# A change to a kernel

A Trainium2 kernel in raw Bass. Each change is traced through the code before it is run; then its result is given, and at the end why.

## The inputs

From the reference program:

~~~python
D_MODEL = 1024
BATCH = 1
SEQ = 256
DEPTH = 4
DEC_BATCH = 8
DEC_SEQ = 8
PAST_LEN = 2048
PAGE_SIZE = 128
N_MIXERS = 4
EPS = 1e-6
CHUNK = 128
D_A = D_MODEL
A_GROUPS = 8
A_GDIM = D_A // A_GROUPS
POOL_WINDOWS = (2, 4, 8, 16)
POOL_GROUPS = len(POOL_WINDOWS)
POOL_GDIM = D_MODEL // POOL_GROUPS
POOL_BUF = max(POOL_WINDOWS) - 1
D_C = D_MODEL
CONV_WIDTH = 31
CONV_BUF = CONV_WIDTH - 1
GDN_HEADS = 8
GDN_DK = 128
GDN_DV = 128
GDN_CONV = 4
GDN_BUF = GDN_CONV - 1
GDN_QKV = GDN_HEADS * (2 * GDN_DK + GDN_DV)
GDN_CHUNK = 64
D_FF = 2816
FFN_CONV = 3
FFN_BUF = FFN_CONV - 1
N_A = (DEPTH + 3) // 4
N_B = (DEPTH + 2) // 4
N_C = (DEPTH + 1) // 4
N_D = DEPTH // 4
kernel_name = 'hybrid_chunkmlp_pool_conformer_gdn_step'
F32 = jnp.float32
~~~

The reference program's inputs, by name, type and shape:

~~~text
x_prompt: float32 [1, 256, 1024]
x_sample: float32 [8, 8, 1024]
state_pool: float32 [1, 8, 15, 1024]
state_conv: float32 [1, 8, 30, 1024]
state_gdn_conv: float32 [1, 8, 3, 3072]
state_gdn_S: float32 [1, 8, 8, 128, 128]
state_ffn_conv: float32 [4, 8, 2, 2816]
norm_mix_g: float32 [4, 1024]
norm_ffn_g: float32 [4, 1024]
norm_final_g: float32 [1024]
a_w_in: float32 [1, 1024, 2048]
a_b_in: float32 [1, 2048]
a_ln_g: float32 [1, 1024]
a_ln_b: float32 [1, 1024]
a_w_s: float32 [1, 8, 128, 128]
a_b_s: float32 [1, 8, 128]
a_w_out: float32 [1, 1024, 1024]
b_w_grp: float32 [1, 4, 256, 256]
b_scale: float32 [1, 1024]
c_w_pw1: float32 [1, 1024, 2048]
c_b_pw1: float32 [1, 2048]
c_w_dw: float32 [1, 31, 1024]
c_b_dw: float32 [1, 1024]
c_ln_g: float32 [1, 1024]
c_ln_b: float32 [1, 1024]
c_w_pw2: float32 [1, 1024, 1024]
c_b_pw2: float32 [1, 1024]
d_w_qkv: float32 [1, 1024, 3072]
d_w_conv: float32 [1, 4, 3072]
d_w_ab: float32 [1, 1024, 16]
d_dt_bias: float32 [1, 8]
d_a_log: float32 [1, 8]
d_w_g: float32 [1, 1024, 1024]
d_o_norm_g: float32 [1, 128]
d_w_out: float32 [1, 1024, 1024]
f_w_up: float32 [4, 1024, 5632]
f_w_dw: float32 [4, 3, 2816]
f_b_dw: float32 [4, 2816]
f_w_down: float32 [4, 2816, 1024]
~~~

## The kernel

This version passes the check below. Parts that the changes do not touch are left out, as marked.

~~~python
from contextlib import ExitStack
import concourse.bass as bass
from concourse import mybir
F32 = mybir.dt.float32
F32R = mybir.dt.float32r
ACT = mybir.ActivationFunctionType
ALU = mybir.AluOpType
P = 128
D = 1024
KT = D // P
SEQ, NB, DEC = 256, 8, 8
NT = SEQ + NB * DEC
# ... lines 13 to 19 left out
CONVW = 31
# ... lines 21 to 27 left out
TW = 3 * P
# ... lines 29 to 65 left out
def htile(layer, ffn):
    return layer * (KT + FT) + (KT if ffn else 0)
def padded_at(h):
    return h + SEQ
class Steps:
    def __init__(self, eng, sem):
        self.eng, self.sem, self.n, self.off = eng, sem, 0, 0
    def mark(self, ins):
        ins.then_inc(self.sem, 1)
        self.n += 1
    def wait(self, but=0):
        self.eng.wait_ge(self.sem, self.off + (self.n - but))
# ... lines 78 to 86 left out
def trunk_kernel(nc, t, out, layers=DEPTH):
    ctx = ExitStack()
    with ctx:
        def sb(name, shape, dt=F32):
            return ctx.enter_context(nc.sbuf_tensor(name, shape, dt))
        def sem(name):
            return ctx.enter_context(nc.semaphore(name))
        bank = [ctx.enter_context(nc.psum_tensor(f"bank{i}", [P, 512], F32)) for i in range(8)]
# ... lines 95 to 113 left out
        R = sb("R", [P, NT])
        sd = sb("sd", [P, NT])
        ssq = sb("ssq", [P, NT])
        sq = [sb(f"sq{i}", [P, TW]) for i in range(2)]
        hbuf = [sb(f"hbuf{i}", [P, NT]) for i in range(2)]
# ... lines 119 to 125 left out
        ones = sb("ones", [P, P])
        ident = sb("ident", [P, P])
# ... lines 128 to 137 left out
        h_mid, h_hi, h_ready = sem("h_mid"), sem("h_hi"), sem("h_ready")
# ... lines 139 to 165 left out
        vp_ready, og_ready, nd_ready = sem("vp_ready"), sem("og_ready"), sem("nd_ready")
# ... lines 167 to 173 left out
        qt_ready = sem("qt_ready")
        kv_scaled, tt_ready, t_turned, t_ready = sem("kv_scaled"), sem("tt_ready"), sem("t_turned"), sem("t_ready")
        masks_turned, masks_ready = sem("masks_turned"), sem("masks_ready")
        l_ready, lv_ready, bt_done, tm_ready = sem("l_ready"), sem("lv_ready"), sem("bt_done"), sem("tm_ready")
        lt_done, b_ready, tb_done, inv_ready = sem("lt_done"), sem("b_ready"), sem("tb_done"), sem("inv_ready")
        w_done, u_done, w_ready = sem("w_done"), sem("u_done"), sem("w_ready")
        sv_done, vs_ready, vs_turned, vns_ready = sem("sv_done"), sem("vs_ready"), sem("vs_turned"), sem("vns_ready")
# ... lines 181 to 186 stand in the diff
            at = COL[name] + i if isinstance(i, int) else i + COL[name]
            return par[:, at:at + 1] if isinstance(at, int) else par[:, bass.ds(at, 1)]
        def tile_of(buf, m, width=NT):
            return buf[:, m * width:(m + 1) * width] if isinstance(m, int) else buf[:, bass.ds(m * width, width)]
# ... lines 191 to 194 left out
        def in_pad(ap, h, first, n):
            at = padded_at(h)
            return ap[:, at:at + NB * (h + DEC)].rearrange("p (b t) -> p b t", b=NB)[:, :, first:first + n]
# ... lines 198 to 256 left out
        LT, TT, kw = two(TW), two(TW), two(TW)
# ... lines 258 to 262 left out
        dc = place(8)
        rqb, rkb, gcb = ([raw[2 + x][:, NT * i:NT * (i + 1)] for x in range(2)] for i in range(3))
        beb = [a[:, :] for a in tmp]
        Tm = [bx[x][:, 0:TW] for x in range(2)]
# ... lines 267 to 271 left out
        LV = [[Gl_free[:, TW * i:TW * (i + 1)] for i in (x, 2 + x)]
              + [Gl_free[:, 4 * TW + 2 * P * i:4 * TW + 2 * P * (i + 1)] for i in (x, 2 + x)]
              + [Gf[:, 2 * NT + 2 * P * x:2 * NT + 2 * P * (x + 1)]] for x in range(2)]
        ftq = [stat[:, 0:QW], mixb[1][:, 0:QW]]
        AB, XG, G1, RW, RN = kh[0], kh[1], LT[0], LT[1], TT[0]
        gT, KD = TT[1], kw[0]
        rnc = kw[1][:, 0:48]
        d_out_banks = [bank[0], bank[1], bank[4], bank[5], bank[0], bank[1], bank[2], bank[3]]
        zeroed = [a[:, NT:TW] for a in (kh + vf)] + VN + [G1, RW, sq[0][:, NT:TW], sq[1][:, NT:TW]] \
# ... lines 281 to 286 stand in the diff
        C_BETA, C_GC, C_KDEC, C_EG, C_BEG = (HEADS * i for i in range(5))
        def tile3(ap):
            return ap.rearrange("p (n t) -> p n t", n=3)
        def bcast(ap, n, w):
            return ap.rearrange("p (n t) -> p n t", n=1).to_broadcast([P, n, w])
        def sampled(ap, n=DEC):
# ... lines 293 to 299 stand in the diff
        LAST = START[phases[-1][0], phases[-1][1]] + phases[-1][2]
        @block.sync
        def _(sp):
            def load_x(i):
                a, z = XPARTS[i][0] * NT, XPARTS[i][1] * NT
                sp.dma_start(X[:, a:z], t["x"][:, a:z]).then_inc(x_in[i], 16)
            def load(name, l, b, k):
                u = b * 4 + (START[name, l] + k)
                if not isinstance(u, int) or u >= SLOTS:
# ... lines 309 to 315 left out
                if name == "f_down":
                    a, z = PARTS[k][0] * P, PARTS[k][1] * P
                    src = arr[b, :, a:z] if isinstance(b, int) else \
                        arr[bass.ds(b, 1), :, a:z].rearrange("a p n -> (a p) n")
                else:
                    z, a = arr.shape[-1], 0
                    src = arr[b * 4 + k, :, :] if isinstance(b, int) else \
                        arr[bass.ds(b * 4 + k, 1), :, :].rearrange("a p n -> (a p) n")
                sp.dma_start(raw[k][:, 0:z - a], src).then_inc(raw_full[k], 16)
# ... lines 325 to 359 left out
            def gdn_state_loads(b):
                for x in range(2):
                    h = b * 2 + x
                    if isinstance(b, int):
                        src = t["d_S"][h]
                    else:
                        sp.wait_ge(stored, b * 64 + 16 * 18)
                        sp.wait_ge(par_in, 16)
                        src = t["d_S"][bass.ds(h, 1), :, :].rearrange("a p n -> (a p) n")
                    sp.dma_start(SS[x], src).then_inc(states_in[x], 16)
            for name, l, n, w in phases:
                first = 0
                if name == "a_in":
# ... lines 373 to 384 left out
                    first = 2
# ... lines 386 to 402 left out
                if name == "d_qk":
                    first = 1
# ... lines 405 to 420 left out
                if name == "d_out":
# ... lines 422 to 427 left out
                    first = 1
# ... lines 429 to 476 left out
        def _(pool):
            pool.memset(ones[:, :], 1.0).then_inc(consts, 1)
            pool.memset(eps[:, :], EPS).then_inc(consts, 1)
            pool.memset(ident[:, :], 0.0).then_inc(consts, 1)
# ... lines 481 to 485 left out
            def split_lo(u, k, w):
# ... lines 487 to 490 left out
                pool.tensor_tensor(wlo[k][:, 0:half], raw[k][:, 0:half], whi[k][:, 0:half].bitcast(F32),
                                   ALU.subtract).then_inc(half_ready, 1)
                pool.tensor_tensor(wlo[k][:, half:w], raw[k][:, half:w], whi[k][:, half:w].bitcast(F32),
                                   ALU.subtract).then_inc(lo_ready, 1)
# ... lines 495 to 530 left out
            def head_lo(h):
                for x in range(2):
                    pool.wait_ge(h_hi, h + (htile(3, False) + x + 1))
                    pool.tensor_tensor(tile_of(Hl, h + x), hbuf[x][:, :], tile_of(Hh, h + x).bitcast(F32),
                                       ALU.subtract).then_inc(h_ready, 1)
# ... lines 536 to 542 stand in the diff
                for x in range(2):
                    h = b * 2 + x
                    pool.wait_ge(kq_ready, h + 1)
                    pool.wait_ge(eg_ready, h + 1)
                    pool.tensor_tensor(WQ[x][:, 0:NT], qh[x][:, 0:NT], eg[x][:, :], ALU.mult).then_inc(qe_ready, 1)
                if isinstance(b, int) and b == 0:
# ... lines 549 to 560 left out
                else:
                    scaled_keys(b + 1)
                    for x in range(2):
                        h = b * 2 + x
                        pool.wait_ge(nd_ready, h + 1)
                        pool.tensor_tensor(dec[x][:, 0:NT], mstrict[:, 0:NT], ndif[x], ALU.subtract).then_inc(diff_ready, 1)
                        pool.wait_ge(qt_ready, h + 1)
                        pool.tensor_tensor(deci[x], mincl[:, 0:NT], ndif[x], ALU.subtract).then_inc(diffi_ready, 1)
# ... lines 569 to 581 left out
            def pooling_bands(g):
# ... lines 583 to 587 left out
                G.wait()
# ... lines 589 to 597 left out
                G.wait()
# ... lines 599 to 606 left out
                G.wait()
                G.mark(pool.affine_select(out=n3, in_=n3, compare_op=ALU.is_ge, fill=0.0, base=w - 1,
                                          pattern=[[-DEC, NB], [-1, DEC]], channel_multiplier=1))
                pool.tensor_tensor(x[:, 0:P], x[:, 0:P], ident[:, :], ALU.subtract).then_inc(band_ready, 1)
                pool.tensor_tensor(y, y, ident[:, :], ALU.subtract).then_inc(band_ready, 1)
                G.wait()
                pool.tensor_tensor(n, n, ident[0:64, 0:64], ALU.subtract).then_inc(band_ready, 1)
# ... lines 614 to 631 left out
            for name, l, n, w in phases:
                u0, first = START[name, l], 0
                if name == "a_in":
# ... lines 635 to 638 left out
                    first = 2
# ... lines 640 to 658 left out
                if name == "d_out":
                    first = 1
# ... lines 661 to 702 left out
                if name == "f_up" and l == 1:
# ... lines 704 to 711 left out
                    first = 5
# ... lines 713 to 720 left out
        def _(pe):
# ... lines 722 to 757 left out
            def out_phase(name, l, tiles_of):
                u0, h0 = START[name, l], htile(l, False)
# ... lines 760 to 762 left out
            def down_phase(l):
                u0, h0 = START["f_down", l], htile(l, True)
# ... lines 765 to 912 left out
            if layers > 2:
# ... lines 914 to 958 left out
                u0, h0 = START["c_pw2", 2], htile(2, False)
# ... lines 960 to 967 left out
            if layers > 3:
# ... lines 969 to 1016 left out
                pe.wait_ge(ab_a, COLS_READY)
                for i in range(1, 6):
                    dst = mixb[2][:, (i - 1) * P:i * P] if i < 5 else mixb[0][:, 0:P]
# ... lines 1020 to 1025 stand in the diff
                        return ap[:, c * P:c * P + w]
                    for x in range(2):
                        h, (ba, bb, bc, bd) = b * 2 + x, bank[4 * x:4 * x + 4]
                        if not isinstance(b, int):
# ... lines 1030 to 1035 left out
                                             start=True, stop=True)
                        pe.wait_ge(kq_ready, h + 1)
                        for c in T3:
                            ins = nc.tensor.matmul(T(bb, c, (P, P, 64)[c]), T(kh[x], c), T(qh[x], c, (P, P, 64)[c]),
                                                   start=True, stop=True)
                        ins.then_inc(kk_done, 1)
                        if not isinstance(b, int):
                            pe.wait_ge(osd_ready, b * 2 + (x - 1))
                            pe.wait_ge(og_ready, b * 2 + (x - 1))
                        turn(bc, kh[x])
                        pe.wait_ge(vf_ready, h + 1)
                        turn(bd, vf[x]).then_inc(kv_turned, 1)
                    for x in range(2):
                        pe.wait_ge(tt_ready, b * 2 + (x + 1))
                        turn(bank[4 * x], TT[x]).then_inc(t_turned, 1)
                    def below(lev, x):
                        if lev == 0:
                            pe.wait_ge(t_ready, b * 2 + (x + 1))
                        else:
                            pe.wait_ge(tm_ready, b * 8 + (2 * (lev - 1) + x + 1))
                        pe.wait_ge(lv_ready, b * 10 + (2 * lev + x + 1))
                        for c in range(3 if lev < 2 else 2):
                            ins = nc.tensor.matmul(T(bank[4 * x], c), T(LV[x][lev], c), T(Tm[x], c), start=True, stop=True)
                        ins.then_inc(lt_done, 1)
                    def change(lev, x):
                        pe.wait_ge(b_ready, b * 10 + (2 * lev + x + 1))
                        if lev == 0:
                            pe.wait_ge(vp_ready, b * 2 + (x + 1))
                        else:
                            pe.wait_ge(inv_ready, b * 10 + (2 * (lev - 1) + x + 1))
# ... lines 1066 to 1091 stand in the diff
                        pe.wait_ge(qt_ready, b * 2 + (x + 1))
                        for c in T3:
# ... lines 1094 to 1099 stand in the diff
                        pe.wait_ge(vn_ready, b * 8 + (x + 1))
                        nc.tensor.matmul(bc[:, 0:P], T(kdec[x], 0), T(VN[x], 0), start=True, stop=True).then_inc(su_done, 1)
                        nc.tensor.matmul(bd[:, 0:64], T(VN[x], 0), QT[x][:, 0:64], start=True, stop=True)
                    def samples_by_state(x):
                        h, ba = b * 2 + x, bank[4 * x]
# ... lines 1105 to 1111 left out
                        nc.tensor.matmul(ba[:, 64:P], T(vp[x], 2), TT[x][:, SEQ:NT], start=False, stop=True)\
                            .then_inc(sv_done, 1)
                    def turn_samples(x):
                        nc.tensor.transpose(bank[4 * x][0:64, P:2 * P], vsT[x][:, 64:128], ident[:, :]).then_inc(vs_turned, 1)
                    for c in range(1, CHUNKS):
# ... lines 1117 to 1123 left out
                        for x in range(2):
# ... lines 1125 to 1127 left out
                            pe.wait_ge(s_ready, b * 8 + (2 * (c - 1) + x + 1))
# ... lines 1129 to 1132 left out
                        for x in range(2):
# ... lines 1134 to 1143 left out
                            if c == 3:
                                pe.wait_ge(vns_ready, h + 1)
                                nc.tensor.matmul(bd[:, SEQ:NT], ident[:, :], vsT[x][:, 0:64], start=True, stop=False)
                                nc.tensor.matmul(bd[:, SEQ:NT], VNs[x], QT[x][:, SEQ:NT], start=False, stop=True)\
                                    .then_inc(o_done, 1)
                    for x in range(2):
                        h = b * 2 + x
                        pe.wait_ge(vx_ready, h + 1)
                        nc.tensor.matmul(bank[4 * x][:, :], T(kdec[x], 2)[0:32, :], VX[x][0:32, 0:512], start=True, stop=True)
                        nc.tensor.matmul(bank[4 * x + 1][:, :], T(kdec[x], 2)[32:64, :], VX[x][32:64, 512:1024],
                                         start=True, stop=True).then_inc(sx_done, 1)
# ... lines 1155 to 1162 stand in the diff
                u0, h0 = START["d_out", 3], htile(3, False)
# ... lines 1164 to 1176 stand in the diff
            firsts = (0, P, NT - P)
            for i, a in enumerate(firsts):
                nc.tensor.matmul(stat[:, i:i + 1], ssq[:, a:a + P], ones[:, 0:1], start=i == 0, stop=False)
            pe.wait_ge(sq_ready, KT * (NORMS + 1))
            for i, a in enumerate(firsts):
                ins = nc.tensor.matmul(stat[:, i:i + 1], sq[1][:, a:a + P], ones[:, 0:1], start=False, stop=i == 2)
            ins.then_inc(stat_done, 1)
            pe.wait_ge(end_inverse, 1)
            for i, (a, z) in enumerate(((0, P), (P, 2 * P), (2 * P, NT))):
                ins = nc.tensor.matmul(mixb[0][:, a:z], R[:, i:i + 1].to_broadcast([P, P]), ident[:, a - firsts[i]:z - firsts[i]],
# ... lines 1187 to 1189 left out
        def _(act):
# ... lines 1191 to 1207 left out
            def hidden_hi(t_, kt, i):
                act.wait_ge(h_mid, t_ + 1)
                separate(kt)
                nc.scalar.activation(tile_of(Hh, kt), hbuf[i][:, :], ACT.Copy).then_inc(h_hi, 1)
            def residual(e, m, i, x_ready, value):
# ... lines 1213 to 1216 left out
                if e == 2:
                    nc.scalar.activation(tile_of(Gf, m), tile_of(X, m), ACT.Copy,
                                         scale=col("gain", m + e * KT)).then_inc(g_hi, 1)
                elif e < NORMS:
                    nc.scalar.activation(tile_of(Gh, m), tile_of(X, m), ACT.Copy,
                                         scale=col("gain", m + e * KT)).then_inc(g_hi, 1)
                nc.scalar.activation(sq[i][:, 0:NT], tile_of(X, m), ACT.Square).then_inc(sq_ready, 1)
# ... lines 1224 to 1231 left out
            def gate_hi(t_, kt, i):
                act.wait_ge(h_mid, t_ + 1)
                separate(kt)
                nc.scalar.activation(tile_of(Hh, kt), mixb[i][:, 0:NT], ACT.Copy).then_inc(h_hi, 1)
            def up_body(l, b, first=False, last=False):
                u0, h0 = START["f_up", l], htile(l, True)
# ... lines 1238 to 1296 left out
            def first_hi(m):
# ... lines 1298 to 1300 left out
                nc.scalar.activation(tile_of(Gh, m), tile_of(X, m), ACT.Copy, scale=col("gain", m)).then_inc(g_hi, 1)
            def first_square(m):
                if m >= 2:
                    act.wait_ge(ssq_ready, m - 1)
                nc.scalar.activation(sq[m % 2][:, 0:NT], tile_of(X, m), ACT.Square).then_inc(sq_ready, 1)
# ... lines 1306 to 1331 left out
            def v_affine(g):
                act.wait_ge(vn_done, g + 1)
                v = tile_of(V3, g)
                nc.scalar.activation(v, v, ACT.Identity, scale=col("a_lg", g), bias=col("a_lb", g)).then_inc(v_ready, 1)
# ... lines 1336 to 1342 left out
            def mixed_hi(g):
                act.wait_ge(h_mid, g + 1)
# ... lines 1345 to 1399 left out
            if layers > 2:
                u0 = START["c_pw1", 2]
                for m in range(KT):
# ... lines 1403 to 1419 left out
                    for j in range(ACTTAPS[m]):
                        k = DVETAPS[m] + j
                        nc.scalar.activation(blocks(product_slots(m)[j]), windows(m % 2, k), ACT.Copy,
                                             scale=col("c_dw", m * CONVW + k)).then_inc(prod_ready, 1)
# ... lines 1424 to 1433 left out
                for m in range(KT):
                    h0 = htile(2, False)
                    act.wait_ge(ca_done, m + 1)
                    act.wait_ge(h_ready, h0 + m - 1)
                    nc.scalar.activation(hbuf[m % 2][:, :], tmp[m % 2][:, :], ACT.Silu,
                                         scale=col("c_lg", m), bias=col("c_lb", m)).then_inc(h_mid, 1)
# ... lines 1440 to 1442 left out
            if layers > 3:
# ... lines 1444 to 1447 left out
                def square(n, i):
                    separate(n)
                    nc.scalar.activation(sq[i][:, 0:NT], tile_of(qk, n), ACT.Square).then_inc(l2sq_ready, 1)
# ... lines 1451 to 1509 left out
                nc.scalar.activation(KD[:, 0:NT], KD[:, 0:NT], ACT.Exp, scale=-1.0).then_inc(ab_a, 1)
                nc.scalar.activation(dc[:, 0:1], col("d_al"), ACT.Exp).then_inc(ab_a, 1)
                act.wait_ge(ab_a, 1)
                nc.scalar.activation(KD[:, 0:NT], KD[:, 0:NT], ACT.Ln, bias=ones[:, 0:1]).then_inc(ab_a, 1)
# ... lines 1514 to 1516 left out
                nc.scalar.activation(gT, mixb[2][:, 0:TW], ACT.Copy).then_inc(ab_a, 1)
# ... lines 1518 to 1524 left out
                nc.scalar.activation(rs[:, :, 0], ns[:, :, 0], ACT.Sqrt, scale=float(P), bias=dc[:, 1:2]).then_inc(ab_a, 1)
                nc.scalar.activation(rs[:, :, 1], ns[:, :, 1], ACT.Sqrt, bias=eps[:, 0:1]).then_inc(ab_a, 1)
# ... lines 1527 to 1557 left out
                def gdn_pair(b, last=False):
# ... lines 1559 to 1569 left out
                    for x in range(2):
                        act.wait_ge(t_turned, b * 2 + (x + 1))
                        nc.scalar.activation(Tm[x], bank[4 * x][:, 0:TW], ACT.Copy).then_inc(t_ready, 1)
                    for lev in range(5):
                        w = (3 if lev < 2 else 2) * P
                        for x in range(2):
                            act.wait_ge(lt_done, b * 10 + (2 * lev + x + 1))
                            nc.scalar.activation(Bm[x][:, 0:w], bank[4 * x][:, 0:w], ACT.Copy).then_inc(b_ready, 1)
# ... lines 1578 to 1597 left out
                    if not (isinstance(b, int) and b == 0):
                        for x in range(2):
                            hidden_hi(b * 2 + (htile(3, False) + x - 2), b * 2 + (x - 2), x)
                    for x in range(2):
                        act.wait_ge(o_done, b * 2 + (x + 1))
                        nc.scalar.activation(sq[x][:, 0:NT], bank[4 * x + 3][:, 0:NT], ACT.Square).then_inc(osq_ready, 1)
                    if not last:
                        act.wait_ge(s_ready, b * 8 + 8)
                        act.wait_ge(sdec_ready, b * 2 + 2)
# ... lines 1607 to 1613 stand in the diff
                    gdn_pair(b)
                gdn_pair(3, True)
                for x in range(2):
                    hidden_hi(htile(3, False) + 6 + x, 6 + x, x)
# ... lines 1618 to 1621 left out
            nc.scalar.activation(sd[:, 0:3], stat[:, 0:3], ACT.Sqrt, scale=1.0 / D, bias=eps[:, 0:1]).then_inc(end_std, 1)
        @block.vector
        def _(dve):
            S = Steps(dve, dve_steps)
            vec = nc.vector
            def hidden_lo(t_, kt, i):
                dve.wait_ge(h_hi, t_ + 1)
                vec.tensor_tensor(tile_of(Hl, kt), hbuf[i][:, :], tile_of(Hh, kt).bitcast(F32),
                                  ALU.subtract).then_inc(h_ready, 1)
            def residual(e, m, i, first, run=ssq):
                if e < NORMS and e != 2:
                    dve.wait_ge(g_hi, m + (e * KT + 1))
                    vec.scalar_tensor_tensor(out=tile_of(Gl, m), in0=tile_of(X, m), scalar=col("gain", m + e * KT),
                                             in1=tile_of(Gh, m).bitcast(F32), op0=ALU.mult,
                                             op1=ALU.subtract).then_inc(g_ready, 1)
# ... lines 1637 to 1639 left out
                if first:
                    vec.tensor_copy(run[:, 0:NT], sq[i][:, 0:NT]).then_inc(ssq_ready, 1)
# ... lines 1642 to 1646 left out
            def factor(ready, value):
                dve.wait_ge(ready, value)
                S.mark(vec.reciprocal(R[:, :], sd[:, :]))
                S.wait()
            def gate_lo(t_, kt, i):
                dve.wait_ge(h_hi, t_ + 1)
                vec.tensor_tensor(tile_of(Hl, kt), mixb[i][:, 0:NT], tile_of(Hh, kt).bitcast(F32),
                                  ALU.subtract).then_inc(h_ready, 1)
            def up_front(l, j, u, i):
# ... lines 1656 to 1662 left out
                S.wait()
                w = j * 4 + l * FT * 4
                S.mark(vec.tensor_scalar(ft[:, 0:n], fp[:, 0:n], col("f", w), None, ALU.mult))
                S.wait()
                S.mark(vec.scalar_tensor_tensor(out=ft[:, 0:n], in0=fp[:, 1:n + 1], scalar=col("f", w + 1),
                                                in1=ft[:, 0:n], op0=ALU.mult, op1=ALU.add))
                S.wait()
                vec.scalar_tensor_tensor(out=ft[:, 0:n], in0=fp[:, 2:n + 2], scalar=col("f", w + 2),
                                         in1=ft[:, 0:n], op0=ALU.mult, op1=ALU.add).then_inc(tap_ready, 1)
            def up_mid(l, j, i):
# ... lines 1673 to 1677 left out
                vec.tensor_tensor(sample(h_), sample(tmp[i]), sil, ALU.mult).then_inc(h_mid, 1)
            def up_body(l, b, first=False):
                u0, h0 = START["f_up", l], htile(l, True)
                for i in range(2):
# ... lines 1682 to 1688 left out
                    if not first:
                        dve.wait_ge(h_mid, j + (h0 - 1))
# ... lines 1691 to 1722 left out
            def first_lo(u, half):
# ... lines 1724 to 1726 left out
                vec.tensor_tensor(wlo[u][:, a:z], raw[u][:, a:z], whi[u][:, a:z].bitcast(F32),
                                  ALU.subtract).then_inc((half_ready, lo_ready)[half], 1)
            def first_gl(m):
                dve.wait_ge(g_hi, m + 1)
                vec.scalar_tensor_tensor(out=tile_of(Gl, m), in0=tile_of(X, m), scalar=col("gain", m),
                                         in1=tile_of(Gh, m).bitcast(F32), op0=ALU.mult,
                                         op1=ALU.subtract).then_inc(g_ready, 1)
            def first_sum(m):
                run = mixb[2][:, 0:NT]
                dve.wait_ge(sq_ready, m + 1)
                if m == 0:
                    vec.tensor_copy(run, sq[0][:, 0:NT]).then_inc(ssq_ready, 1)
# ... lines 1739 to 1767 left out
            def mix_gate(g):
# ... lines 1769 to 1771 left out
                bs, src, t_ = bsb[:, g * 128:(g + 1) * 128], mixo[g % 2], sq[g % 2]
# ... lines 1773 to 1780 left out
                S.wait()
                vec.tensor_tensor(hm[g % 4][:, :], t_[:, 0:NT], tile_of(U3, g), ALU.mult).then_inc(h_mid, 1)
# ... lines 1783 to 1838 left out
            if layers > 1:
# ... lines 1840 to 1850 left out
                h0, u0 = htile(1, False), START["b_grp", 1]
# ... lines 1852 to 1868 left out
            if layers > 2:
# ... lines 1870 to 1891 left out
                def taps(m, first, end):
# ... lines 1893 to 1895 left out
                    for k in range(first, end):
                        w, o, src = col("c_dw", m * CONVW + k), blocks(taken[k % 2][:, 0:NT]), windows(m % 2, k)
                        S.wait(1)
# ... lines 1899 to 1902 left out
                        else:
                            ins = vec.scalar_tensor_tensor(out=o if k < last else blocks(tile_of(Z3, m)), in0=src,
                                                           scalar=w, in1=o, op0=ALU.mult, op1=ALU.add)
                        S.mark(ins)
                    if first <= last < end:
                        z = tile_of(Z3, m)
                        S.wait()
                        S.mark(vec.tensor_tensor(z, z, taken[1 - last % 2][:, 0:NT], ALU.add))
                def combine(m):
                    dve.wait_ge(conv_done, m + 1)
                    S.wait()
                    z = tile_of(Z3, m)
                    ins = vec.tensor_tensor(z, z, mixb[m % 2][:, 0:NT], ALU.add)
                    if m == KT - 1:
                        S.mark(ins)
                        S.wait()
                        dve.wait_ge(prod_sums, 4 * m + 7)
                        ins = vec.tensor_tensor(z, z, product_slots(m)[1], ALU.add)
# ... lines 1921 to 1941 left out
                h0 = htile(2, False)
                for m in range(KT):
                    if m >= 2:
                        dve.wait_ge(h_mid, h0 + m - 1)
# ... lines 1946 to 1952 left out
            if layers > 3:
# ... lines 1954 to 1969 left out
                def qk_front(u, n, k, i, st):
# ... lines 1971 to 1977 left out
                    S.wait()
                    S.mark(vec.tensor_scalar(ft, fp[:, 0:w], col("d_cw", st * 4), None, ALU.mult))
                    for c in range(1, 4):
                        S.wait()
                        ins = vec.scalar_tensor_tensor(out=ft, in0=fp[:, c:w + c], scalar=col("d_cw", st * 4 + c),
# ... lines 1983 to 2005 left out
                S.wait()
                vec.tensor_scalar(G1[:, 0:NT], KD[:, 0:NT], dc[:, 0:1], -1.0, ALU.mult, ALU.mult).then_inc(ab_v, 1)
# ... lines 2008 to 2011 left out
                S.wait()
# ... lines 2013 to 2019 left out
                vec.reciprocal(rnc, rnc).then_inc(ab_v, 1)
# ... lines 2021 to 2027 left out
                S.wait()
# ... lines 2029 to 2044 left out
                def differences(b, x, dst, mask):
# ... lines 2046 to 2048 left out
                    for c in range(3):
                        a, z = c * P, min((c + 1) * P, NT)
                        k_ = h + (c * 5 * HEADS + C_GC)
                        sc = cols[:, k_:k_ + 1] if isinstance(h, int) else cols[:, bass.ds(k_, 1)]
                        ins = vec.scalar_tensor_tensor(out=dst[x][:, a:z], in0=gcb[x][:, a:z], scalar=sc, in1=mask[:, a:z],
                                                       op0=ALU.subtract, op1=ALU.min)
# ... lines 2055 to 2068 stand in the diff
                queries(0)
                for dst, mask in ((dec, mstrict), (deci, mincl)):
                    for x in range(2):
                        differences(0, x, dst, mask)
                def gdn_pair(b, last=False):
                    later = not (isinstance(b, int) and b == 0)
                    for x in range(2):
                        h, (ba, bb, bc, bd) = b * 2 + x, bank[4 * x:4 * x + 4]
# ... lines 2077 to 2080 left out
                        S.mark(vec.tensor_tensor(tile3(Bm[x]), tile3(LT[x]), bcast(mlev[0], 3, P), ALU.mult))
                        S.wait()
                        vec.tensor_tensor(tile3(TT[x]), bcast(ident[:, :], 3, P), tile3(Bm[x]), ALU.subtract)\
                            .then_inc(tt_ready, 1)
                    for x in range(2):
                        h, (ba, bb, bc, bd) = b * 2 + x, bank[4 * x:4 * x + 4]
                        dve.wait_ge(kv_turned, h + 1)
                        for dst, src, name in ((kw[x], bc, C_BEG), (kdec[x], bc, C_KDEC)):
                            ins = vec.tensor_tensor(tile3(dst), tile3(src[:, 0:TW]), column(name, h).to_broadcast([P, 3, P]),
                                                    ALU.mult)
                            if name == C_KDEC:
# ... lines 2092 to 2111 stand in the diff
                        if lev < 2:
                            dve.wait_ge(decay_ready, b * 4 + (lev + 3))
                            vec.tensor_tensor(QT[lev], bank[4 * lev + 1][:, 0:NT], deci[lev], ALU.mult).then_inc(qt_ready, 1)
                    for c in range(CHUNKS):
                        r = c % 2 * CHUNK
                        for x in range(2):
# ... lines 2118 to 2121 left out
                            vec.tensor_copy(VN[x][r:r + CHUNK, c * P:(c + 1) * P],
                                            bank[4 * x + 1][r:r + CHUNK, c * P:(c + 1) * P]).then_inc(vn_ready, 1)
                        if c == 0 and later:
                            dve.wait_ge(stored, b * 64 + 16 * 18)
                        if c == 3:
                            dve.wait_ge(vs_turned, b * 2 + 2)
                            vec.tensor_copy(VNs[1][0:64, :], bank[4][0:64, P:2 * P]).then_inc(vns_ready, 1)
                        for x in range(2):
                            bc = bank[4 * x + 2]
                            dve.wait_ge(su_done, b * 8 + (2 * c + x + 1))
                            if c == 0:
                                vec.tensor_copy(Sst[x], bc[:, 0:P]).then_inc(s_ready, 1)
                            else:
                                at = c * CHUNK + CHUNK - 1
# ... lines 2136 to 2146 stand in the diff
                            vec.tensor_copy(vsT[x], bank[4 * x][:, 0:P]).then_inc(vs_ready, 1)
                        if c == 2:
                            dve.wait_ge(vs_turned, b * 2 + 1)
                            vec.tensor_copy(VNs[0][0:64, :], bank[0][0:64, P:2 * P]).then_inc(vns_ready, 1)
                    if not last:
                        queries(b + 1)
                    for x in range(2):
# ... lines 2154 to 2156 left out
                        S.mark(vec.tensor_tensor(SS[x][:, 0:512], SS[x][:, 0:512], bank[4 * x][:, :], ALU.add))
                        vec.tensor_tensor(SS[x][:, 512:1024], SS[x][:, 512:1024], bank[4 * x + 1][:, :], ALU.add)\
                            .then_inc(ss_ready, 1)
                        dve.wait_ge(osq_ready, h + 1)
                        dve.wait_ge(h_ready, h + (htile(3, False) - 1))
                        vec.scalar_tensor_tensor(out=hbuf[x][:, :], in0=bank[4 * x + 3][:, 0:NT], scalar=col("d_on"),
                                                 in1=tile_of(GT, h), op0=ALU.mult, op1=ALU.mult).then_inc(og_ready, 1)
                gdn_pair(0)
                with dve.Fori(1, 3) as b:
                    S.enter(b, 1, PAIR_STEPS)
# ... lines 2167 to 2177 stand in the diff
            dve.wait_ge(end_std, 1)
            vec.reciprocal(R[:, 0:3], sd[:, 0:3]).then_inc(end_inverse, 1)
            dve.wait_ge(end_spread, 1)
            for m in range(KT):
# ... lines 2182 to 2184 left out
def lay_out(i):
# ... lines 2186 to 2209 left out
    def spread(v):
        a = np.zeros((4, 32), np.float32)
        a[1:4, 0:HEADS] = v
        return a.reshape(P, 1)
# ... lines 2214 to 2254 left out
    lev = [((j // (2 * s) == q // (2 * s)) & (j % (2 * s) >= s) & (q % (2 * s) < s)) for s in (2, 4, 8, 16, 32)]
    lev = [(j // 2 == q // 2) & (j < q)] + lev
# ... lines 2257 to 2274 left out
        return np.ascontiguousarray(a).reshape(shape).astype(np.float32, copy=False)
# ... lines 2276 to 2304 left out
~~~

## The check

Each version is built for the chip and then run in the instruction-level simulator with its race detector on. The run must end, and the outputs must be finite and agree with the reference within bounds. A version can fail by a data race, a semaphore race, a deadlock, NaN or inf, wrong values, a read of memory that it has not written, or a refusal by the build. The simulator fills memory that was never written with NaN and refuses most reads of bytes that still belong to an earlier tile. The race detector takes semaphore waits and drains, with what follows from them, as order. Queue order serves between TensorE's matmuls and transposes, except in the row-tile case below; on another engine it does not order a compute instruction's write after an earlier compute instruction's read, whatever the distance. It also counts as data races, when nothing orders them, two engines on one PSUM bank and 32-partition quadrant, reads included; two matmuls from different row tiles of one tiling mode into one bank and quadrant; and two Pool instructions in which different Q7 cores both read or both write the same 16 partitions, the cores being counted from each operand's start partition. A wait on an engine's compute instruction covers its earlier compute instructions. Most reads of SBUF or PSUM bytes last written under another tensor's name are refused, padding included.

## Change 1, to the kernel above

~~~diff
--- before.py
+++ after.py
@@ -181,6 +181,7 @@
         vx_ready, sdec_ready, sx_done, ss_ready = sem("vx_ready"), sem("sdec_ready"), sem("sx_done"), sem("ss_ready")
         vn_ready, ws_done, su_done, s_ready = sem("vn_ready"), sem("ws_done"), sem("su_done"), sem("s_ready")
         o_done, osq_ready, osum_done, osd_ready = sem("o_done"), sem("osq_ready"), sem("osum_done"), sem("osd_ready")
+        rinv_ready, spread_done = sem("rinv_ready"), sem("spread_done")
         end_std, end_inverse, end_spread = sem("end_std"), sem("end_inverse"), sem("end_spread")
         y_ready, y_stored, fout, stored = sem("y_ready"), sem("y_stored"), sem("fout"), sem("stored")
         def col(name, i=0):
@@ -281,6 +282,8 @@
             + [f[:, 0:3] for f in fpad]
         scr_g = nc.dram_tensor("scr_g", [HEADS, 2, NT], F32).ap()
         scr_n = nc.dram_tensor("scr_n", [2 * HEADS, NT], F32).ap()
+        rinv = [dc[:, 2 + 3 * x:5 + 3 * x] for x in range(2)]
+        TOKENS = ((0, 0, P), (P, P, 2 * P), (NT - P, 2 * P, NT))
         GDN_STORED = 18 + 1 + 2 * HEADS
         ZEROS = 9 + len(zeroed) + len(VNs)
         BETA, GC, KDEC, EG = 0, 32, 64, 96
@@ -293,7 +296,7 @@
             return ap.rearrange("p (b t) -> p b t", b=NB)
         G_READY, RW_READY, RN_READY, ROWS_READY = 3, 4, 5, 6
         LN_READY, GT_READY, SQRT_READY, RW_READY_A, COLS_READY = 3, 4, 7, 9, 10
-        PAIR_STEPS = 14
+        PAIR_STEPS = 6
         block = ctx.enter_context(nc.Block())
         NORMS = 2 * layers
         phases = [p for p in PHASES if p[1] < layers]
@@ -536,7 +539,7 @@
             def scaled_keys(b):
                 for x in range(2):
                     if not (isinstance(b, int) and b == 0):
-                        pool.wait_ge(tb_done, b * 10 + (x - 1))
+                        pool.wait_ge(tb_done, b * 2 + (x - 1))
                     pool.wait_ge(k_ready, b * 2 + (x + 1))
                     pool.tensor_tensor(kb[x][:, 0:NT], kh[x][:, 0:NT], beb[x], ALU.mult).then_inc(kb_ready, 1)
             def gdn_pair(b, last=False):
@@ -1020,6 +1023,11 @@
                     nc.tensor.transpose(dst, mlev[i], ident[:, :]).then_inc(masks_turned, 1)
                 pe.wait_ge(evac, u0 + 16)
                 pe.wait_ge(qk_ready, 24)
+                def spread(x, dst):
+                    for i, (first, a, z) in enumerate(TOKENS):
+                        ins = nc.tensor.matmul(dst[:, a:z], rinv[x][:, i:i + 1].to_broadcast([P, P]),
+                                               ident[:, a - first:z - first], start=True, stop=True)
+                    ins.then_inc(spread_done, 1)
                 def gdn_pair(b):
                     T3 = range(3)
                     def T(ap, c, w=P):
@@ -1066,26 +1074,25 @@
                         for c in range(3 if lev < 2 else 2):
                             ins = nc.tensor.matmul(T(bank[4 * x + 3], c), T(TT[x], c), T(Bm[x], c), start=True, stop=True)
                         ins.then_inc(bt_done, 1)
-                    def change_turned(lev, x):
-                        if lev == 0:
-                            pe.wait_ge(kv_scaled, b * 2 + (x + 1))
-                        if lev == 4:
-                            pe.wait_ge(b_ready, b * 10 + (2 * lev + x + 1))
-                            pe.wait_ge(inv_ready, b * 10 + (2 * (lev - 1) + x + 1))
-                        for c in range(3 if lev < 2 else 2):
+                    def last_change_turned(x):
+                        pe.wait_ge(b_ready, b * 10 + (9 + x))
+                        pe.wait_ge(inv_ready, b * 10 + (7 + x))
+                        pe.wait_ge(kv_scaled, b * 2 + (x + 1))
+                        for c in range(2):
                             ins = nc.tensor.matmul(T(bank[4 * x + 2], c), T(Bm[x], c), T(TT[x], c), start=True, stop=True)
                         ins.then_inc(tb_done, 1)
                     for lev in range(5):
-                        below(lev, 0)
-                        if lev > 0:
-                            change_turned(lev - 1, 1)
-                        below(lev, 1)
-                        if lev < 4:
-                            change(lev, 0)
-                        change_turned(lev, 0)
-                        if lev < 4:
-                            change(lev, 1)
-                    change_turned(4, 1)
+                        for x in range(2):
+                            below(lev, x)
+                        if lev in (2, 3) and not isinstance(b, int):
+                            pe.wait_ge(rinv_ready, b * 1)
+                            pe.wait_ge(qt_ready, b * 2 + (lev - 1))
+                            spread(lev - 2, bank[4 * (lev - 2) + 1])
+                        for x in range(2):
+                            if lev < 4:
+                                change(lev, x)
+                            else:
+                                last_change_turned(x)
                     for x in range(2):
                         ba, bb, bc, bd = bank[4 * x:4 * x + 4]
                         pe.wait_ge(inv_ready, b * 10 + (9 + x))
@@ -1094,6 +1101,8 @@
                             w = (P, P, 64)[c]
                             ins = nc.tensor.matmul(T(ba, c, w), T(kw[x], c), T(TT[x], c, w), start=True, stop=True)
                         ins.then_inc(w_done, 1)
+                        if not isinstance(b, int):
+                            pe.wait_ge(h_mid, b * 2 + (htile(3, False) + x - 1))
                         nc.tensor.matmul(T(bb, 0), T(TT[x], 0), T(vp[x], 0), start=True, stop=True).then_inc(u_done, 1)
                     for x in range(2):
                         bc, bd = bank[4 * x + 2], bank[4 * x + 3]
@@ -1155,8 +1164,10 @@
                     for x in range(2):
                         pe.wait_ge(osq_ready, b * 2 + (x + 1))
                         pe.wait_ge(s_ready, b * 8 + (7 + x))
-                        nc.tensor.matmul(bank[4 * x + 2][:, 0:NT], ones[:, :], sq[x][:, 0:NT], start=True, stop=True)\
-                            .then_inc(osum_done, 1)
+                        for i, (first, _, _) in enumerate(TOKENS):
+                            ins = nc.tensor.matmul(bank[4 * x + 2][:, TW + i:TW + i + 1], sq[x][:, first:first + P], ones[:, 0:1],
+                                                   start=True, stop=True)
+                        ins.then_inc(osum_done, 1)
                 gdn_pair(0)
                 with pe.Fori(1, 4) as b:
                     gdn_pair(b)
@@ -1164,13 +1175,18 @@
                 for m in range(4):
                     pe.wait_ge(ss_ready, 7 + m // 2)
                     unit(u0 + m, m, Hh, Hl, d_out_banks[m][:, 0:NT], range(6), ready=(h_ready, h0), end=False)
+                    if m == 0:
+                        pe.wait_ge(rinv_ready, 4)
+                        for x in range(2):
+                            pe.wait_ge(s_ready, 31 + x)
+                            spread(x, bank[4 * x + 2])
                 for m in range(4):
                     unit(u0 + m, m, Hh, Hl, d_out_banks[m][:, 0:NT], range(6, KT), start=False, ready=(h_ready, h0), skip=6)
                 for m in range(4, KT):
                     pe.wait_ge(evac, u0 + m - 2)
                     if m >= 6:
-                        pe.wait_ge(osd_ready, 7)
                         pe.wait_ge(og_ready, 7)
+                        pe.wait_ge(h_mid, h0 + 7)
                     unit(u0 + m, m % 4, Hh, Hl, d_out_banks[m][:, 0:NT], range(KT))
                 ffn(3)
             pe.wait_ge(ssq_ready, KT * NORMS + KT - 1)
@@ -1607,7 +1623,7 @@
                         growth(b + 1)
                     for x in range(2):
                         act.wait_ge(osum_done, b * 2 + (x + 1))
-                        nc.scalar.activation(sq[x][:, 0:NT], bank[4 * x + 2][:, 0:NT], ACT.Sqrt, scale=1.0 / P,
+                        nc.scalar.activation(rinv[x], bank[4 * x + 2][:, TW:TW + 3], ACT.Sqrt, scale=1.0 / P,
                                              bias=eps[:, 0:1]).then_inc(osd_ready, 1)
                 gdn_pair(0)
                 with act.Fori(1, 3) as b:
@@ -2055,14 +2071,13 @@
                         if c < 2:
                             S.mark(ins)
                     ins.then_inc(diff_ready if dst is dec else diffi_ready, 1)
-                def head_invert(h, x, i):
-                    dve.wait_ge(osd_ready, h + (x + 1))
-                    q = sq[x][:, NT // 4 * i:NT // 4 * (i + 1)]
-                    S.mark(vec.reciprocal(q, q))
-                def head_scale(h, x):
-                    S.wait()
+                def head_inverse(n):
+                    dve.wait_ge(osd_ready, n)
+                    vec.reciprocal(dc[:, 2:8], dc[:, 2:8]).then_inc(rinv_ready, 1)
+                def head_scale(h, x, src):
+                    dve.wait_ge(spread_done, h + (x + 1))
                     dve.wait_ge(og_ready, h + (x + 1))
-                    vec.tensor_tensor(hbuf[x][:, :], hbuf[x][:, :], sq[x][:, 0:NT], ALU.mult).then_inc(h_mid, 1)
+                    vec.tensor_tensor(hbuf[x][:, :], hbuf[x][:, :], src[:, 0:NT], ALU.mult).then_inc(h_mid, 1)
                 S.wait()
                 keys(0, 0)
                 keys(0, 1)
@@ -2092,20 +2107,25 @@
                                 ins.then_inc(kv_scaled, 1)
                             else:
                                 S.mark(ins)
+                    if later:
+                        head_inverse(b * 2)
                     for lev in range(5):
                         w = (3 if lev < 2 else 2) * P
-                        for x in range(2):
-                            if lev < 4:
+                        if lev < 4:
+                            for x in range(2):
                                 dve.wait_ge(bt_done, b * 8 + (2 * lev + x + 1))
                                 vec.tensor_tensor(Tm[x][:, 0:w], Tm[x][:, 0:w], bank[4 * x + 3][:, 0:w], ALU.subtract)\
                                     .then_inc(tm_ready, 1)
-                            if later and x == 1 and lev < 4:
-                                head_invert(b * 2 - 2, lev // 2, 2 * (lev % 2))
-                            dve.wait_ge(tb_done, b * 10 + (2 * lev + x + 1))
-                            vec.tensor_tensor(TT[x][:, 0:w], TT[x][:, 0:w], bank[4 * x + 2][:, 0:w], ALU.subtract)\
-                                .then_inc(inv_ready, 1)
-                        if later and 2 <= lev < 4:
-                            head_invert(b * 2 - 2, lev - 2, 1)
+                            for x in range(2):
+                                dve.wait_ge(tm_ready, b * 8 + (2 * lev + x + 1))
+                                vec.transpose(TT[x][:, 0:w], Tm[x][:, 0:w]).then_inc(inv_ready, 1)
+                        else:
+                            for x in range(2):
+                                dve.wait_ge(tb_done, b * 2 + (x + 1))
+                                vec.tensor_tensor(TT[x][:, 0:w], TT[x][:, 0:w], bank[4 * x + 2][:, 0:w], ALU.subtract)\
+                                    .then_inc(inv_ready, 1)
+                        if later and lev in (2, 3):
+                            head_scale(b * 2 - 2, lev - 2, bank[4 * (lev - 2) + 1])
                         if lev == 4 and not last:
                             keys(b + 1, 0)
                             keys(b + 1, 1)
@@ -2136,11 +2156,6 @@
                                 dve.wait_ge(s_ready, b * 8 + (2 * (c - 1) + x + 1))
                                 vec.scalar_tensor_tensor(out=Sst[x], in0=Sst[x], scalar=eg[x][:, at:at + 1], in1=bc[:, 0:P],
                                                          op0=ALU.mult, op1=ALU.add).then_inc(s_ready, 1)
-                        if c == 0 and later:
-                            head_invert(b * 2 - 2, 0, 3)
-                            head_invert(b * 2 - 2, 1, 3)
-                            head_scale(b * 2 - 2, 0)
-                            head_scale(b * 2 - 2, 1)
                         if c in (0, 2):
                             x = c // 2
                             dve.wait_ge(sv_done, b * 2 + (x + 1))
@@ -2167,11 +2182,9 @@
                     gdn_pair(b)
                 S.leave(1, 2)
                 gdn_pair(3, True)
-                for i in range(4):
-                    for x in range(2):
-                        head_invert(6, x, i)
+                head_inverse(8)
                 for x in range(2):
-                    head_scale(6, x)
+                    head_scale(6, x, bank[4 * x + 2])
                 out_phase("d_out", 3, plain_add, d_out_banks)
                 dve.wait_ge(stored, 16 * GDN_STORED)
                 ffn(3)
~~~

### Trace

1. Hunks in order.
- Semaphores `rinv_ready`, `spread_done` are added.
- `rinv` names `dc[:, 2:5]` and `dc[:, 5:8]`; `TOKENS` holds (first, a, z) triples.
- `PAIR_STEPS` goes from 14 to 6.
- Pool `scaled_keys`: the `tb_done` wait goes from 10 to 2 per pair.
- PE: new `spread`; `change_turned` becomes `last_change_turned`, level 4 only; level loop reordered, with spreads into banks 1 and 5.
- PE: an `h_mid` wait before the `u_done` matmul.
- PE: column sums go to columns 384 to 386 of banks 2 and 6.
- PE `d_out`: spreads into banks 2 and 6 after unit 0; the m >= 6 wait becomes `h_mid`.
- ACT: Sqrt writes `rinv`.
- DVE: `head_inverse`, a new `head_scale`, `vec.transpose` of `Tm` into `TT`, removal of `head_invert` and new end calls.

2. Does `vec.transpose(TT[x][:, 0:w], Tm[x][:, 0:w])` compute a 128×128 transpose? The Trainium skill's VectorE page says it transposes 32×32 blocks independently. The masks use `s in (2, 4, 8, 16, 32)` after the pair level. Thus level 0 fills blocks of 4, level 1 of 8, level 2 of 16, level 3 of 32. Through level 3, everything off the 32×32 diagonal blocks of `Tm` is exactly zero, because `LV` is masked and products of block-diagonal matrices stay so. Transposing each block in place is then the whole transpose. Level 4 (s = 32, blocks of 64) crosses blocks, and exactly that level keeps the PE product and the subtraction. Widths 384 and 256 are multiples of 32. The third column block, 8-token samples, is complete after level 1, so omitting it for levels 2 and 3 is right. This holds.

3. Is the level order safe? `Tm` is written by DVE with `tm_ready` at b*8+2*lev+x+1; the transpose waits for that number. `TT` is overwritten after both `bt_done` waits, so PE's read in `change` is finished. The next write of `Tm[x]` follows `bt_done` of the next level, and `change(lev, x)` waits on `inv_ready` at b*10+(2*(lev-1)+x+1), the transpose's completion. For b=1: level 0 raises `inv_ready` to 11 and 12, level 3 to 17 and 18, level 4 to 19 and 20. `last_change_turned` waits 17+x; the `w_done` section waits 19+x. Counts agree.

4. Do the reordered bank uses race? Bank 4x is rewritten by `below(lev+1)` after `change(lev)` waited on `b_ready`, so ACT's copy has ended. ACT's next `Bm` write waits on `lt_done` of a later PE instruction, covering the earlier `Bm` read. Bank 4x+3 is rewritten after `below` waited on the preceding `tm_ready`. Bank 4x+2 is rewritten only at level 4, after `kv_scaled`, whose increment is on the later KDEC operation and covers `kw`.

5. `tb_done` now rises 2 per pair. For b=1, `scaled_keys` waits 1 and 2, formerly 9 and 10: the same final products. DVE waits b*2+x+1. Printed uses are consistent.

6. Column sums: `sq[x][:, first:first+P]` as stationary and `ones[:, 0:1]` moving give one sum per token on its partition. The firsts are 0, 128, 192, ending at 320 = NT. Each matmul is its own `start=True` group; per the Trainium skill's PSUM page this clears bits, not data, so the three columns survive. ACT reads `TW:TW+3`, all written. Bank reads by DVE ended by the `s_ready` wait; the next pair's `turn(bc, ...)` waits on `osd_ready`. In the next pair, ACT's writes of `sq` follow a later `o_done`.

7. Does `spread` map tokens back? For i=2, first=192, a=256, z=320: `ident[:, 64:128]` selects partitions 64 to 127, tokens 256 to 319. The repeated stationary column matches the form used with `R` at the kernel's end. All 320 columns are written.

8. `rinv` lifetime: both halves are written by Sqrt before `head_inverse(b * 2)` sees `osd_ready`. Its reciprocal covers columns 2 to 7, exactly both halves. `rinv_ready` is 1, 2, 3 in pairs 1 to 3 and 4 at the end, matching PE. ACT's next overwrite follows `osum_done`, hence both earlier spreads. Printed uses of `dc` otherwise are columns 0 and 1. The placement behind `place(8)` is left out, so whether its bytes are reused after the last pair cannot be read.

9. Banks 1 and 5: DVE's `QT` reads end at `qt_ready` b*2+1 and b*2+2, waited at levels 2 and 3. `head_scale` waits `spread_done` b*2-1+x: 1, 2, then 3, 4, then 5, 6. PE rewrites `bb` only after `h_mid` reaches ht+b*2+x-1, which is that very `head_scale`'s increment. The `og_ready` wait also orders the in-place `hbuf` update.

10. Is there a cycle in a pair? DVE inverts before the level loop, needing only the previous pair's ACT Sqrt. PE spreads after `below(2, x)`; DVE reaches the level-2 scale after `bt_done`, and PE goes on to `change(2, x)` after spreading. ACT's `hidden_hi` follows the level copies. No cycle appears.

11. Step count: removed `head_invert` marks were 4 at x==1, 2 at levels 2 and 3, and 2 at c==0: eight. 14−8 = 6, matching two `Bm` marks, two `kw` marks and two `SS` marks. The removed `S.wait` guarded `sq`, which DVE no longer alters.

12. The end: PE's unit 0 now precedes the spreads that free `head_scale(6, x)`. Could unit 0 need something ACT makes only after `hidden_hi` of heads 6 and 7? Its first part reads heads 0 to 5, made available by the end of pair 3. Pool and the loads show `first = 1` for `d_out`, which suggests unit 0 is prepared early; ACT's corresponding line is left out. This is the one deadlock risk that stays unread.

13. Final banks: spreads into 2 and 6 wait on `rinv_ready` 4, after all ACT reads, and `s_ready` 31 and 32. Unit 6 rewrites bank 2 after `h_mid` h0+7, the last read by `head_scale(6, 0)`; bank 3 is covered by `og_ready` 7. Bank 6 is read by `head_scale(6, 1)`, and full-range units need the hidden tile that follows it. `spread_done` reaches 8.

14. No fault follows from the printed lines. The riskiest new access is the block transpose, closed by the level masks and the retained level-4 product. The unread early split of unit 0 and the placement of `dc` keep some doubt. The forecast is a pass.

Verdict before the run: it passes the check (chance of passing: 79 in 100).

### Result

The version passed the check. It also gave the right result on a Trainium2 chip.

## Why change 1 passed

A near version failed with a data race:

~~~text
PsumBankConflict: PSUM bank conflict (core 0): PE WRITE(bank2) and the earlier Activation READ(bank2) both use PSUM bank 2, partitions 0-31, and nothing orders them: the earlier instruction is Activation instruction #1066 and engine PE is only synchronized with Activation instructions through #1063.
Prior Instruction I-11266 : ACT Activation wait:S[osum_done]>=1 out=[dt.float32@M_set+10890:[[10976, 128], [1, 3]]] in=[dt.float32@bank2_set+384:[[512, 128], [1, 3]], dt.float32@eps_set:[[1, 128], [1, 1]], 0.0078125, 0] func=ActivationFunctionType.Sqrt  update:S[osd_ready]++1
[cut]
~~~

From that version to this one:

~~~diff
--- before.py
+++ after.py
@@ -1049,4 +1049,5 @@
                         ins.then_inc(kk_done, 1)
                         if not isinstance(b, int):
+                            pe.wait_ge(osd_ready, b * 2 + (x - 1))
                             pe.wait_ge(og_ready, b * 2 + (x - 1))
                         turn(bc, kh[x])
~~~

The most exposed place is banks 2 and 6 where one pair hands over to the next. ACT's new Sqrt reads `bank[4 * x + 2][:, TW:TW + 3]`, and in the next pair PE rewrites that bank with `turn(bc, kh[x])`. `pe.wait_ge(osd_ready, b * 2 + (x - 1))` keeps it right: for b = 1 it waits 1 and 2, the increments of those Sqrts.

The near version lacks only that line. Its message shows instruction I-11266, the Sqrt waiting on `osum_done` 1 and reading `bank2_set+384`, against a PE write of bank 2. PE was synchronized with ACT only through #1063, while the read is #1066. The PE instruction is cut off; likely it is `turn(bc, kh[0])`.

The remaining `og_ready` wait cannot serve. DVE's `og_ready` operation waits on `osq_ready`, the earlier Square, and never on the Sqrt. `rinv_ready` does cover the Sqrt through `head_inverse`, but in a pair PE waits for it only at levels 2 and 3, after the turn.

Distinct columns would not excuse the pair. The rule comes from the message and the Trainium skill's PSUM page alike: two engines on one bank and quadrant conflict, reads included. The near version on a chip is not run.

The trace in hindsight. Step 6 decided the case: it closed the Sqrt's read of columns 384 to 386 with "the next pair's `turn(bc, ...)` waits on `osd_ready`", the very line the near version lacks. It did not say that `og_ready` alone would fall short. Recounted and right: `PAIR_STEPS` 14 − 8 = 6, `inv_ready` 11 to 20 for b = 1, `spread_done` reaching 8, `rinv_ready` reaching 4. Step 8 left open whether the bytes of `dc` are reused, and step 12 whether unit 0 could deadlock on a left-out ACT line; the pass settles both for the simulator, and the chip run also ended with the right result.

To carry over. When a change moves or narrows a PSUM read, check that a wait of the bank's next writer covers that read itself, directly or through another engine's wait on it, since a wait on another engine's later-looking result may cover only an earlier instruction, and separate columns of one bank do not help.
